# Trunk of gated token-mixing, two gated FFNs and windowed attention with norms

A Trainium2 kernel in raw Bass, and a series of changes to it. Each change is traced through the code, then its result is given.

The kernel runs five instruction streams over activations held in SBUF: SP loads inputs and weight units, Pool splits weights into high and low parts, PE multiplies, ACT applies table functions and makes high parts, and DVE makes low parts and residual sums. Each stage is a `repeat` loop with a peeled first and last trip: four `v_block` trips, eight gated token-mixing groups, eleven FFN chunks, eight attention head pairs and eleven more FFN chunks. Attention runs twenty software-pipelined steps per pair, with three slots for `prob` and its row statistics and a row maximum subtracted before `Exp`. Projection and output results go through shared PSUM banks in an order fixed by `plan`, counted by `p_done` on PE's side and `p_read` on DVE's. Counting semaphores with computed thresholds order every exchange between engines and DMAs.

## The inputs

The reference program's inputs, by name, type and shape:

~~~text
x: float32 [1, 1024, 1024]
norm_mix_g: float32 [2, 1024]
norm_ffn_g: float32 [2, 1024]
final_g: float32 [1024]
a_w_in: float32 [1, 1024, 4096]
a_v_gain: float32 [1, 2048]
a_w_s: float32 [1, 8, 128, 128]
a_b_s: float32 [1, 8, 128]
a_w_out: float32 [1, 2048, 1024]
b_w_qkv: float32 [1, 1024, 3072]
b_rel_bias: float32 [1, 16, 192]
b_w_out: float32 [1, 1024, 1024]
ffn_w_gate: float32 [2, 1024, 2816]
ffn_w_up: float32 [2, 1024, 2816]
ffn_w_down: float32 [2, 2816, 1024]
~~~

## The kernel

This version passes the check below. Parts that the changes do not touch are left out, as marked.

~~~python
from contextlib import ExitStack
import concourse.bass as bass
from concourse import mybir
F32 = mybir.dt.float32
F32R = mybir.dt.float32r
ALU = mybir.AluOpType
ACT = mybir.ActivationFunctionType
P = 128
SEQ = 1024
D = 1024
KT = D // P
HALF = SEQ // 2
NH2 = SEQ // HALF
UNIT = 1024
CHUNK = 64
EPS = 1e-6
GMLP = 2 * D
GROUPS = 8
GDIM = GMLP // GROUPS
BLOCKS = SEQ // P
CB = GMLP // 512
HEADS = 16
HD = D // HEADS
PAIRS = HEADS // 2
LEFT = 8 * CHUNK // P
WIN = (LEFT + 1) * P
N_REL = 192
SHIFT = P
SPLIT = 512 - SHIFT
REV = WIN + P - 1
MASKED = -1e30
D_FF = 2816
CHUNKS = D_FF // (2 * P)
Y_DVE = 5
RAW = 2
RING = 6
U_V = CB * 4
U_G = GROUPS * 4
U_F = CHUNKS * 6
U_B = PAIRS * 4
B_V, B_G = 0, U_V
B_F1 = B_G + U_G
B_B = B_F1 + U_F
B_F2 = B_B + U_B
UNITS = B_F2 + U_F
def ge(eng, sem, value):
    if isinstance(value, int) and value <= 0:
        return
    eng.wait_ge(sem, value)
def repeat(eng, n, body):
    body(0, True, False)
    with eng.Fori(1, n - 1) as it:
        body(it, False, False)
    body(n - 1, False, True)
def trunk(nc, x_t, gains, v_gain, w_s_t, b_s, rel_rev, ident_d, w_units, out_t):
    v_scratch = nc.dram_tensor("v_scratch", [BLOCKS, P, GMLP], F32).ap()
    rel_scratch_t = nc.dram_tensor("rel_scratch", [HEADS, REV], F32)
    rel_scratch = rel_scratch_t.ap()
    with ExitStack() as ctx:
        def sb(name, shape, dt=F32, at=ctx):
            return at.enter_context(nc.sbuf_tensor(name, shape, dt))
        def sem(name):
            return ctx.enter_context(nc.semaphore(name))
        bank = [ctx.enter_context(nc.psum_tensor(f"bank{i}", [P, 512], F32)) for i in range(4)]
        scores = ctx.enter_context(nc.psum_tensor("scores", [P, 1024], F32))
        probs_t = ctx.enter_context(nc.psum_tensor("probs_t", [P, 1024], F32))
# ... lines 67 to 159 left out
        y_out = sem("y_out")
        def r32(ap):
            return ap.bitcast(F32)
        def toks(h):
            return slice(h * HALF, (h + 1) * HALF)
        NORMS = ["load", "G", "F1", "B", "F2"]
# ... lines 166 to 174 left out
        def sums(n, h):
            return atmp[0] if (n, h) == (3, 0) else acc
        def square_buffer(n, h, k):
            return atmp[1 if (n, h) == (3, 0) else k % 2]
        def mean_bank(n, h):
            return bank[4 + h] if NORMS[n] in ("load", "B") else bank[4 * h]
        def out_events(name, lo, hi):
            return [((name, n), n % 2) for n in range(lo, hi)]
# ... lines 183 to 191 left out
            else:
                order[pair] += out_events("out0", 0, KT) + [(("out1", n), 2 + n % 2) for n in range(KT)]
        plan = [(pair, event, b) for pair in order for event, b in order[pair]]
        number = {(pair, event): n for n, (pair, event, b) in enumerate(plan)}
        before = {(pair, event): max([m for m in range(n) if plan[m][2] == b], default=-1)
                  for n, (pair, event, b) in enumerate(plan)}
        bank_of = {(pair, event): bank[b] for pair, event, b in plan}
        P_BODY = len(order[1])
        def by_pair(table, it, event):
            if isinstance(it, int):
                return table[it, event]
            assert all(table[pair, event] == table[1, event] + (pair - 1) * P_BODY for pair in range(1, PAIRS - 1))
            return it * P_BODY + (table[1, event] - P_BODY)
        def p_number(it, what, i=0):
            return by_pair(number, it, (what, i))
        def p_bank(it, what, i=0):
            return bank_of[it if isinstance(it, int) else 1, (what, i)]
        V_1 = {0: (0, 1, 2), 1: (3, 4, 5, 6), 2: (7,)}
        OUT1P = {3: (0, 1), 4: (2,), 5: (3, 4), 6: (5,), 7: (6, 7)}
        OUT0 = {13: (0, 1), 14: (2,), 15: (3,), 16: (4,), 17: (5,), 18: (6,), 19: (7,)}
        NEXT_Q = [{8: (0,), 9: (1, 2), 11: (3, 4), 13: (5, 6), 14: (7,)}, {16: (0,), 17: (1, 2), 18: (3, 4), 19: (5,)}]
        LAG = 3
        STEPS = 16 + LAG + 1
        def step(s):
            return 2 * (s // 4) + s % 2, s % 4 // 2
        def window(s):
            return max(0, LEFT - step(s)[0]) * P
        def pt_tiles(pt, s):
            return pt[s // 2 % 2][:, s % 2 * (WIN // P) + window(s) // P:(s % 2 + 1) * (WIN // P), :]
        def flipped(ap):
            return ap.rearrange("p (t c) -> p t c", c=P)[:, :, ::-1]
        def tiled(ap):
            return ap.rearrange("p (t c) -> p t c", c=P)
        def rows_of(head):
            return slice(head * HD, (head + 1) * HD)
        def v2_part(h, lo):
            quarters = v2[:, 4 * h:4 * h + 4, :, :].rearrange("p t a (b c) -> p t (a b) c", c=HD)
            return quarters[:, :, 1:3, :] if lo else quarters[:, :, 0::3, :]
        def by_head(ap):
            return ap[:, :].rearrange("p (t a c) -> p t a c", t=4, a=2)
        block = ctx.enter_context(nc.Block())
        @block.sync
        def _(sp):
            def unit(u, r, split):
                ge(sp, w_split, split)
                src = w_units[u] if isinstance(u, int) else w_units[bass.ds(u, 1), :, :].rearrange("u p n -> (u p) n")
                sp.dma_start(raw[r][:, :], src).then_inc(raw_in[r], 16)
            def load_x(h):
                for k in range(KT):
                    sp.dma_start(x[:, k, toks(h)], x_t[k][:, toks(h)]).then_inc(x_in[h][k], 16)
# ... lines 242 to 257 left out
            for k in [0, 1, 5, 2, 3, 6, 4, 7]:
# ... lines 259 to 262 left out
                sp.dma_start(out_t[k][:, toks(1)], x[:, k, toks(1)]).then_inc(y_out, 16)
            sp.wait_ge(y_out, 16 * NH2 * KT)
        @block.gpsimd
        def _(pool):
            def split(u, r, loads, slot):
# ... lines 268 to 271 left out
                pool.tensor_tensor(w_lo[slot][:, :], raw[r][:, :], r32(w_hi[slot][:, :]),
                                   ALU.subtract).then_inc(w_split, 1)
            def units(base, count, per, used, peeled=1):
                def one(it):
                    for s in range(per):
                        used(it, s)
                        split(it * per + (base + s), (base + s) % RAW,
                              it * (16 * per // RAW) + 16 * ((base + s) // RAW + 1), s)
# ... lines 280 to 283 left out
            def used_v(it, s):
                if s < 3:
                    ge(pool, v_used, it * 3 + (s - 2))
                else:
                    ge(pool, v_done, it * 8)
# ... lines 289 to 325 left out
            for h, tiles in ((0, range(KT)), (1, range(Y_DVE, KT))):
                pool.wait_ge(sq_done, 8 * (NH2 * 4 + h) + 8)
                for k in tiles:
                    pool.tensor_scalar(x[:, k, toks(h)], x[:, k, toks(h)], gain[:, 4, k:k + 1], None, ALU.mult
                                       ).then_inc(y_gained, 1)
                pool.wait_ge(rstd_done, 2 * (NH2 * 4 + h) + 2)
                for k in tiles:
                    scaled += 1
# ... lines 334 to 336 left out
        def _(pe):
# ... lines 338 to 344 left out
            def w(slot, lo, hi):
                return w_hi[slot][:, lo:hi], w_lo[slot][:, lo:hi]
            def hn(k, sl):
                return hn_hi[:, k, sl], hn_lo[:, k, sl]
# ... lines 349 to 358 left out
            def mean(n, h):
                pe.wait_ge(acc_done, 7 * (NH2 * n + h) + 7)
                pe.matmul(mean_bank(n, h)[:, :], ones[:, :], sums(n, h)[:, :], start=True, stop=True).then_inc(mean_done, 1)
            def v_block(it, first, last):
# ... lines 363 to 378 left out
                def make(j):
                    h, f = divmod(j, 2)
                    ge(pe, s.full, it * 4 + (j - 1))
                    event(it, h, f, s, hooks.get(j, ()))
# ... lines 383 to 413 left out
                    def mean_0():
                        pe.wait_ge(s.full, it * 4 + 3)
                        mean(norm + 1, 0)
# ... lines 417 to 419 left out
            def gmlp_event(it, h, f, s, hooks):
                def u(f):
                    pe.wait_ge(v_gelu, (CB - 1) * BLOCKS + 2 * f + 2)
                    project([bank[2 * f + 1][:, :]], f, it * 4 + (B_G + f), h, 0, None, hooks)
# ... lines 424 to 426 left out
                elif f == 0:
                    u(0)
                    u(1)
                pe.wait_ge(vs_lo, it * 8 + (4 * h + 4))
                pe.wait_ge(ws_lo_done, it + 1)
                ch = slice(f * P, (f + 1) * P)
# ... lines 433 to 435 left out
            def ffn_event(u0, norm):
                def event(it, h, f, s, hooks):
                    project([bank[2 * f][:, :], bank[2 * f + 1][:, :]], 2 * f, it * 6 + (u0 + 2 * f), h, norm, s.mm, hooks)
                return event
            def fill(it, what, i=0):
                ge(pe, p_read, by_pair(before, it, (what, i)) + 1)
                return p_bank(it, what, i)
# ... lines 443 to 448 left out
            def out_product(it, name, n, slot):
                out = fill(it, name, n)
                if name == "out1p":
                    pe.wait_ge(o_lo_done, it * 2)
                product(out[:, :], w(slot, n * P, (n + 1) * P), (o_hi[:, :], o_lo[:, :]), True, True, p_done)
# ... lines 454 to 468 left out
            def transpose_probs(it, s):
                i = step(s)[0]
                pe.wait_ge(normed, it * 16 + (s + 1))
                ge(pe, pt_lo_done, it * 16 + s)
                for j in range(max(0, LEFT - i), LEFT + 1):
                    t = pe.transpose(probs_t[:, j * P:(j + 1) * P], prob[s % 3][:, j * P:(j + 1) * P], ident[:, :])
                t.then_inc(t_done, 1)
            def values(it, c):
                i, head = step(2 * c)
                pe.wait_ge(p_read, p_number(it, "vt", (i + 1) // 4) + 1)
                pe.wait_ge(pt_lo_done, it * 16 + (2 * c + 2))
                if c % 2 == 0:
                    ge(pe, o_added, it * 8 + c)
                both = [(key, 0, 2) for key in range(max(0, i - LEFT + 1), i + 1)]
                for key, q, n in both + ([(i - LEFT, 0, 1)] if i >= LEFT else []) + [(i + 1, 1, 1)]:
                    tiles = WIN // P
                    at = q * tiles + key - (i + q - LEFT)
                    cols = slice((2 * head + q) * P, (2 * head + q + n) * P)
                    out = bank[3][:, cols]
                    if n == 2:
                        out = tiled(out)
                    parts = [pt[c % 2][:, at:at + tiles:tiles - 1, :] if n == 2 else pt[c % 2][:, at, :]
                             for pt in (pt_hi, pt_lo)]
                    pe.matmul(out, v2[:, key, head, :], parts[0], start=head == 0 and key == both[0][0] and n == 2, stop=False)
                    mm = pe.matmul(out, v2[:, key, head, :], parts[1], start=False, stop=head == 1 and q == 1)
                    if q == 1:
                        mm.then_inc(pv_done, 1)
            def attention(it, first, last):
# ... lines 497 to 501 left out
                else:
                    for what, slot in (("k", 1), ("v", 2)):
                        for h in range(NH2 if what == "k" else 1):
                            for k in range(KT):
                                part(it, what, h, k, u + slot, slot)
                for m in range(STEPS):
                    if m < 16:
                        scores_of(it, m)
                    if 0 <= m - LAG < 16:
                        transpose_probs(it, m - LAG)
                    for k in V_1.get(m, ()):
                        part(it, "v", 1, k, u + 2, 2)
                    if m in (1, 3):
                        h = m // 2
                        pe.wait_ge(p_read, p_number(it, "v", h) + 1)
                        out = fill(it, "vt", h)
                        for t in range(4):
                            tr = pe.transpose(out[:, t * P:(t + 1) * P], atmp[h][:, t * P:(t + 1) * P], ident[:, :])
                        tr.then_inc(p_done, 1)
                    for h in range(NH2 if not last else 0):
                        for k in NEXT_Q[h].get(m, ()):
                            part(it, "q", h, k, u + 3, 3)
                    if m >= 5 and m % 2 == 1:
                        values(it, (m - 5) // 2)
                    for n in OUT1P.get(m, ()) if not first else ():
                        out_product(it, "out1p", n, 0)
                    for n in OUT0.get(m, ()):
                        if n == 0:
                            pe.wait_ge(w_split, (u + (3 if last else 4)) * 2 + 2)
                            pe.wait_ge(o_lo_done, it * 2 + 1)
                        out_product(it, "out0", n, 3 if last else 0)
                if not last:
                    for k in range(6, KT):
                        part(it, "q", 1, k, u + 3, 3)
                    return
                pe.wait_ge(o_lo_done, it * 2 + 2)
                for n in range(KT):
                    out_product(it, "out1", n, 3)
                    if n == 1:
                        mean(3, 0)
            pe.wait_ge(small_in, 48)
            pe.wait_ge(consts, 1)
            mean(0, 0)
            repeat(pe, CB, v_block)
            def gmlp(it, first, last):
                hidden("G", B_G, 4, it, last, 0, gmlp_event, y_hi, y_lo, {})
            repeat(pe, GROUPS, gmlp)
            def ffn1(it, first, last):
                hooks = {1: ((1, lambda: mean(1, 1)),)} if first else {}
                hidden("F1", B_F1, 6, it, last, 1, ffn_event(B_F1, 1), h_hi, h_lo, hooks)
# ... lines 552 to 555 left out
                def hook():
                    mean(3, 1)
                def banks_free():
                    pe.wait_ge(p_read, p_number(PAIRS - 1, "out1", 7) + 1)
# ... lines 560 to 564 left out
        def _(act):
            def square(n, h, k):
                x_final(act, n, h, k)
                halves = NH2 * n + h
                if k == 0:
                    ge(act, mean_done, halves)
                    dst = sums(n, h)
                else:
                    ge(act, acc_done, 7 * halves + max(0, k - (1 if (n, h) == (3, 0) else 2)))
                    dst = square_buffer(n, h, k)
                act.activation(dst[:, :], x[:, k, toks(h)], ACT.Square).then_inc(sq_done, 1)
            def std(n, h):
                act.wait_ge(mean_done, NH2 * n + h + 1)
                act.activation(rstd[h][:, :], mean_bank(n, h)[:, :], ACT.Sqrt, bias=eps[:, 0:1]).then_inc(std_done, 1)
            def squares(n, h, lo=0):
                for k in range(lo, KT):
                    square(n, h, k)
            def hi_tiles(n, h, lo=0, hi=KT):
                for k in range(lo, hi if n < 4 else 0):
                    act.wait_ge(hn_full, 16 * n + 8 * h + k + 1)
                    act.activation(hn_hi[:, k, toks(h)], full[k % 2][:, :], ACT.Copy).then_inc(hn_hi_done, 1)
            def last_half(n, event_3):
                squares(n, 0)
                if n == 1:
                    event_3()
                std(n, 0)
                if n > 1:
                    event_3()
                hi_tiles(n, 0)
                squares(n, 1)
                std(n, 1)
            vst = [atmp[0], atmp[1], full[0], full[1]]
            def v_block(it, first, last):
                for t in range(BLOCKS):
                    r = t % 4
                    act.wait_ge(v_done, it * 8 + (t + 1))
                    ge(act, v_ssq, it * 8 + (t - 3))
                    if not (first and t < 4):
                        act.wait_ge(v_out[r], it * 32 + 16 * (t // 4))
                    act.activation(vst[r][:, :], bank[t][:, :], ACT.Gelu_apprx_tanh).then_inc(v_gelu, 1)
# ... lines 605 to 607 left out
                    act.dma_start(dst, vst[r][:, :]).then_inc(v_out[r], 16)
            def load_v(g, h):
                cols = slice(g * GDIM, (g + 1) * GDIM) if isinstance(g, int) else bass.ds(g * GDIM, GDIM)
                act.dma_start(v_raw[h][:, :, :], v_scratch[4 * h:4 * h + 4, :, cols].rearrange("t p n -> p t n")
                              ).then_inc(v_in[h], 16)
            def load_ws(g):
                if isinstance(g, int):
                    w_src, b_src = w_s_t[g], b_s[g:g + 1, :]
                else:
                    w_src = w_s_t[bass.ds(g, 1), :, :].rearrange("g q p -> (g q) p")
                    b_src = b_s[bass.ds(g, 1), :]
                act.dma_start(ws_raw[:, :], w_src).then_inc(ws_in, 16)
                act.dma_start(bs[:, :], b_src.broadcast_to([P, P])).then_inc(ws_in, 16)
            def hi_of_event(s, it, j, dst):
                act.wait_ge(s.full, it * 4 + (j + 1))
                h, f = divmod(j, 2)
                act.activation(dst[:, f, toks(h)], full[f][:, :], ACT.Copy).then_inc(s.hi, 1)
            def v_his(it, h):
                act.wait_ge(v_in[h], (it + 1) * 16)
                ge(act, hid["G"].mm, it * 4 + (2 * h - 2))
                for t in range(4):
                    act.activation(v_hi[h][:, t, :], v_raw[h][:, t, :], ACT.Copy,
                                   scale=rv[:, 4 * h + t:4 * h + t + 1]).then_inc(vs_hi, 1)
            def gmlp(it, first, last):
                s = hid["G"]
                if not last:
                    for h in range(NH2):
                        act.wait_ge(vs_lo, it * 8 + (4 * h + 4))
                        load_v(it + 1, h)
                act.wait_ge(ws_masked, it + 1)
                ge(act, s.mm, it * 4)
                act.activation(ws_hi[:, :], ws_raw[:, :], ACT.Copy).then_inc(ws_hi_done, 1)
                def event(j):
                    f = j % 2
                    act.wait_ge(s.mm, it * 4 + (j + 1))
                    act.activation(atmp[f][:, :], bank[2 * f + 1][:, :], ACT.Gelu_apprx_tanh).then_inc(s.act, 1)
                    hi_of_event(s, it, j, y_hi)
                    if f == 1 and not last:
                        v_his(it + 1, j // 2)
                for j in range(3):
                    event(j)
                if last:
                    last_half(1, lambda: event(3))
                    return
                event(3)
                act.wait_ge(ws_lo_done, it + 1)
                load_ws(it + 1)
            def ffn(name, n):
                def one(it, first, last):
                    s = hid[name]
                    def event(j):
                        f = j % 2
                        act.wait_ge(s.mm, it * 4 + (j + 1))
                        act.activation(atmp[f][:, :], bank[2 * f][:, :], ACT.Silu).then_inc(s.act, 1)
                        hi_of_event(s, it, j, h_hi)
                    for j in range(4):
                        if last and j == 3:
                            last_half(n, lambda: event(3))
                        else:
                            event(j)
                        if first and j == 0:
                            hi_tiles(n - 1, 1)
                return one
            def load_bias(pair):
                act.dma_start(bias[:, :, :], bass.AP(rel_scratch_t, pair * (2 * REV), [[1, P], [REV, 2], [1, WIN]])
                              ).then_inc(bias_in, 16)
            def p_hi_part(it, what, i, dst, src=None, scale=1.0):
                act.wait_ge(p_done, p_number(it, what, i) + 1)
                act.activation(dst, src if src is not None else p_bank(it, what, i)[:, :], ACT.Copy,
                               scale=scale).then_inc(p_hi, 1)
            def attention(it, first, last):
                def query_hi(it, h, name="q"):
                    act.wait_ge(p_done, p_number(it, name, h) + 1)
                    for head in range(2):
                        op = act.activation(flipped(q2[rows_of(head), head, toks(h)]),
                                            tiled(p_bank(it, name, h)[rows_of(head), :]), ACT.Copy, scale=HD ** -0.5)
                    op.then_inc(p_hi, 1)
                def key_hi(h):
                    act.wait_ge(p_done, p_number(it, "k", h) + 1)
                    for to in range(2):
                        for head in range(2):
                            op = act.activation(k2_hi[rows_of(head if to == 0 else 1 - head), head, toks(h)],
                                                p_bank(it, "k", h)[rows_of(head), :], ACT.Copy)
                    op.then_inc(p_hi, 1)
                def o_move(tiles):
                    act.wait_ge(pv_done, it * 8 + (2 * tiles + 2))
                    ge(act, o_added, it * 8 + 2 * tiles)
                    for head in range(2):
                        act.activation(o_side[rows_of(head), :], bank[3][rows_of(1 - head), head * 2 * P:(head + 1) * 2 * P],
                                       ACT.Copy).then_inc(o_moved, 1)
                if first:
                    load_bias(0)
                    query_hi(-1, 0)
                    key_hi(0)
                    hi_tiles(2, 1)
                    query_hi(0, 1, "q first")
                else:
                    key_hi(0)
                key_hi(1)
                for m in range(STEPS):
                    if 0 <= m - 1 < 16:
                        s = m - 1
                        off = window(s)
                        c = slice(s % 3, s % 3 + 1)
                        act.wait_ge(neg_done, it * 16 + (s + 1))
                        act.activation(prob[s % 3][:, off:], prob[s % 3][:, off:], ACT.Exp, bias=negmax[:, c],
                                       accum_out=rowsum[:, c]).then_inc(exp_done, 1)
                    if 0 <= m - LAG < 16:
                        s = m - LAG
                        act.wait_ge(t_done, it * 16 + (s + 1))
                        ge(act, pv_done, it * 8 + (s // 2 - 1))
                        act.activation(pt_tiles(pt_hi, s), tiled(probs_t[:, window(s):WIN]), ACT.Copy
                                       ).then_inc(pt_hi_done, 1)
                    if 0 <= m - 2 < 16:
                        s = m - 2
                        c = slice(s % 3, s % 3 + 1)
                        act.wait_ge(inv_done, it * 16 + (s + 1))
                        act.activation(prob[s % 3][:, window(s):], prob[s % 3][:, window(s):], ACT.Copy,
                                       scale=rowinv[:, c]).then_inc(normed, 1)
                    if m in (1, 3):
                        p_hi_part(it, "vt", m // 2, v2_part(m // 2, False), by_head(p_bank(it, "vt", m // 2)))
                    if m == 16 and not last:
                        load_bias(it + 1)
                    if m in (8, 12, 16, 19):
                        o_move((m - 7) // 4)
                    if m in (12, 19):
                        act.wait_ge(o_added, it * 8 + (4 if m == 12 else 8))
                        if m == 19 or not first:
                            act.wait_ge(p_done, p_number(it, "out0" if m == 19 else "out1p", 7) + 1)
                        act.activation(flipped(o_hi[:, :]), tiled(o_full[:, :]), ACT.Copy).then_inc(o_hi_done, 1)
                    if m == 14 and not last:
                        query_hi(it, 0)
                    if m >= 13 and last:
                        square(3, 0, m - 13)
                if not last:
                    query_hi(it, 1)
                else:
                    squares(3, 0, 7)
                    std(3, 0)
                    hi_tiles(3, 0)
                    squares(3, 1)
                    std(3, 1)
            act.wait_ge(consts, 1)
            for h in range(NH2):
                squares(0, h)
                std(0, h)
                hi_tiles(0, h)
            act.wait_ge(hn_done, 16)
            repeat(act, CB, v_block)
            act.wait_ge(v_sum, CB)
            act.activation(rv[:, :], ssq[:, :], ACT.Sqrt, bias=eps[:, 0:1], scale=1.0 / GMLP).then_inc(rv_std, 1)
            for r in range(4):
                act.wait_ge(v_out[r], 2 * CB * 16)
            act.wait_ge(rel_out, 16)
            for h in range(NH2):
                load_v(0, h)
            load_ws(0)
            act.wait_ge(rv_done, 1)
            for h in range(NH2):
                v_his(0, h)
            repeat(act, GROUPS, gmlp)
            repeat(act, CHUNKS, ffn("F1", 2))
# ... lines 770 to 772 left out
        def _(dve):
            def add_squares(n, h, k):
                base = 7 * (NH2 * n + h)
                dve.wait_ge(sq_done, 8 * (NH2 * n + h) + k + 1)
                ge(dve, acc_done, base + k - 1)
                dve.tensor_tensor(sums(n, h)[:, :], sums(n, h)[:, :], square_buffer(n, h, k)[:, :],
                                  ALU.add).then_inc(acc_done, 1)
            def inverse(n, h, between=lambda: None):
                dve.wait_ge(std_done, NH2 * n + h + 1)
                for piece in range(2):
                    cols = slice(piece * HALF // 2, (piece + 1) * HALF // 2)
                    dve.reciprocal(rstd[h][:, cols], rstd[h][:, cols]).then_inc(rstd_done, 1)
                    if piece == 0:
                        between()
                dve.wait_ge(rstd_done, 2 * (NH2 * n + h) + 2)
            def tile_full(n, h, k):
                e = 16 * n + 8 * h + k
# ... lines 790 to 793 left out
            def tile_lo(n, h, k):
                dve.wait_ge(hn_hi_done, 16 * n + 8 * h + k + 1)
                dve.tensor_tensor(hn_lo[:, k, toks(h)], full[k % 2][:, :], r32(hn_hi[:, k, toks(h)]),
                                  ALU.subtract).then_inc(hn_done, 1)
            def tiles(n, h):
                for k in range(KT + 1):
# ... lines 800 to 815 left out
            def last_half(s, it, n, add, event_3):
                sum_squares(n, 0, lambda k: add(0, k))
                if n == 1:
                    event_3()
                    inverse(n, 0, lambda: add(1, 0))
                    add(1, 1)
                else:
                    inverse(n, 0)
                    event_3()
                if n == 4:
                    sum_squares(4, 1, lambda k: add(1, k))
                    inverse(4, 1)
                    return
                dve.wait_ge(s.lo, it * 4 + 4)
                ops = tile_ops(n, 0)
                for k in range(KT):
                    ops[k]()
                    if n > 1 or k > 1:
                        add(1, k)
                for op in ops[KT:]:
                    op()
                sum_squares(n, 1)
                inverse(n, 1)
# ... lines 839 to 849 left out
            def split_product(s, it, j, lo, hi_part, in1, up):
# ... lines 851 to 854 left out
                dve.tensor_tensor(lo[:, f, toks(h)], full[f][:, :], r32(hi_part[:, f, toks(h)]),
                                  ALU.subtract).then_inc(s.lo, 1)
            def adds(s, it):
                def add(h, n):
                    d = 8 * h + n
                    dve.wait_ge(s.down, it * 16 + (d + 1))
                    dve.tensor_tensor(x[:, n, toks(h)], bank[4 + d % 4][:, :], x[:, n, toks(h)],
                                      ALU.add).then_inc(s.added, 1)
                return add
            def all_adds(s, it):
                add = adds(s, it)
                for h in range(NH2):
                    for k in range(KT):
                        add(h, k)
            def v_los(it, h, tiles):
                for t in tiles:
                    dve.wait_ge(vs_hi, it * 8 + (4 * h + t + 1))
                    dve.scalar_tensor_tensor(v_lo[h][:, t, :], v_raw[h][:, t, :], rv[:, 4 * h + t:4 * h + t + 1],
                                             r32(v_hi[h][:, t, :]), ALU.mult, ALU.subtract).then_inc(vs_lo, 1)
            def gmlp(it, first, last):
                s = hid["G"]
                dve.wait_ge(ws_in, (it + 1) * 32)
                dve.memset(ws_raw[CHUNK:P, 0:CHUNK], 0.0).then_inc(ws_masked, 1)
                dve.wait_ge(ws_hi_done, it + 1)
                dve.tensor_tensor(ws_lo[:, :], ws_raw[:, :], r32(ws_hi[:, :]), ALU.subtract).then_inc(ws_lo_done, 1)
                def event(j):
                    f = j % 2
                    dve.wait_ge(s.mm, it * 4 + (j + 1))
                    ge(dve, s.full, it * 4 + j)
                    g_col = vgain[:, 2 * it + f:2 * it + f + 1] if isinstance(it, int) else vgain[:, bass.ds(it * 2 + f, 1)]
                    dve.scalar_tensor_tensor(tiled(mixed[:, :]), tiled(bank[2 * f][:, :]), g_col,
                                             bs[:, None, :].broadcast_to([P, 4, P]), ALU.mult, ALU.add).then_inc(mix_done, 1)
                    dve.wait_ge(mix_done, it * 4 + (j + 1))
                    dve.wait_ge(s.act, it * 4 + (j + 1))
                    split_product(s, it, j, y_lo, y_hi, atmp[f][:, :], mixed[:, :])
# ... lines 890 to 904 left out
            def ffn(name, n):
                def one(it, first, last):
                    s = hid[name]
                    def event(j):
                        f = j % 2
                        dve.wait_ge(s.act, it * 4 + (j + 1))
                        split_product(s, it, j, h_lo, h_hi, atmp[f][:, :], bank[2 * f + 1][:, :])
                    for j in range(3):
                        event(j)
                        if first and j == 0:
                            dve.wait_ge(s.lo, 1)
                            tiles(n - 1, 1)
                            dve.wait_ge(hn_done, 16 * n)
                    if last:
                        last_half(s, it, n, adds(s, it), lambda: event(3))
                        if n == 4:
                            for k in range(Y_DVE):
                                dve.scalar_tensor_tensor(x[:, k, toks(1)], x[:, k, toks(1)], gain[:, 4, k:k + 1],
                                                         rstd[1][:, :], ALU.mult, ALU.mult).then_inc(y_full, 1)
                    else:
                        event(3)
                        all_adds(s, it)
                return one
            def p_lo_part(it, what, i, number, dst, hi_part, src=None):
                src = src if src is not None else p_bank(it, what, i)[:, :]
                dve.wait_ge(p_hi, it * 6 + (2 + number))
                dve.tensor_tensor(dst, src, hi_part, ALU.subtract).then_inc(p_read, 1)
            def query_lo(it, h, name="q", number=None):
                dve.wait_ge(p_hi, it * 6 + (2 + 5 + h) if number is None else number)
                for head in range(2):
                    op = dve.scalar_tensor_tensor(flipped(q2[rows_of(1 - head), head, toks(h)]),
                                                  tiled(p_bank(it, name, h)[rows_of(head), :]), HD ** -0.5,
                                                  flipped(r32(q2[rows_of(head), head, toks(h)])), ALU.mult, ALU.subtract)
                op.then_inc(p_read, 1)
            def mask_bias(it):
                dve.wait_ge(bias_in, (it + 1) * 16)
                dve.memset(bias[CHUNK:P, :, WIN - CHUNK:WIN], MASKED).then_inc(bias_masked, 1)
                dve.memset(bias[0:CHUNK, :, 0:CHUNK], MASKED).then_inc(bias_masked, 1)
            def attention(it, first, last):
                def out_add(name, h, n):
                    dve.wait_ge(p_done, p_number(it, name, n) + 1)
                    dve.tensor_tensor(x[:, n, toks(h)], p_bank(it, name, n)[:, :], x[:, n, toks(h)],
                                      ALU.add).then_inc(p_read, 1)
                def v_copy(h):
                    dve.wait_ge(p_done, p_number(it, "v", h) + 1)
                    dve.tensor_copy(atmp[h][:, :], p_bank(it, "v", h)[:, :]).then_inc(p_read, 1)
                def keys_lo(h, number):
                    dve.wait_ge(p_hi, it * 6 + (2 + number))
                    for head in range(2):
                        rows = rows_of(head)
                        op = dve.tensor_tensor(k2_lo[rows, head, toks(h)], p_bank(it, "k", h)[rows, :],
                                               r32(k2_hi[rows, head, toks(h)]), ALU.subtract)
                    op.then_inc(p_read, 1)
                def o_add(tiles):
                    ge(dve, o_hi_done, it * 2 + tiles // 2)
                    dve.wait_ge(o_moved, it * 8 + (2 * tiles + 2))
                    for head in range(2):
                        rows = rows_of(head)
                        dve.tensor_tensor(o_full[rows, tiles % 2 * 2 * P:(tiles % 2 + 1) * 2 * P],
                                          bank[3][rows, head * 2 * P:(head + 1) * 2 * P], o_side[rows, :],
                                          ALU.add).then_inc(o_added, 1)
                if first:
                    query_lo(-1, 0, "q", 1)
                    keys_lo(0, 0)
                    v_copy(0)
                    tiles(2, 1)
                    query_lo(0, 1, "q first", 3)
                    keys_lo(1, 2)
                    for head in range(2):
                        dve.memset(r32(k2_lo[rows_of(1 - head), head, :]), 0.0).then_inc(k2_zero, 1)
                    mask_bias(0)
                else:
                    for h in range(NH2):
                        keys_lo(h, 1 + h)
                    v_copy(0)
                for m in range(STEPS):
                    if 0 <= m - 2 < 16:
                        s = m - 2
                        c = slice(s % 3, s % 3 + 1)
                        dve.wait_ge(exp_done, it * 16 + (s + 1))
                        dve.reciprocal(rowinv[:, c], rowsum[:, c]).then_inc(inv_done, 1)
                    if m < 16:
                        off = window(m)
                        c = slice(m % 3, m % 3 + 1)
                        dve.wait_ge(qk_done, it * 16 + (m + 1))
                        if m == 0:
                            dve.wait_ge(bias_masked, it * 2 + 2)
                        ge(dve, t_done, it * 16 + (m - 2))
                        dve.sem_inc(step_begun)
                        dve.tensor_tensor_reduce(prob[m % 3][:, off:], scores[:, SHIFT + off:SHIFT + WIN],
                                                 bias[:, step(m)[1], off:], 1.0, -3.0e38, ALU.add, ALU.max,
                                                 rowmax[:, c]).then_inc(biased, 1)
                        dve.wait_ge(biased, it * 16 + (m + 1))
                        dve.tensor_scalar(negmax[:, c], rowmax[:, c], -1.0, None, ALU.mult).then_inc(neg_done, 1)
                    if 0 <= m - LAG < 16:
                        s = m - LAG
                        dve.wait_ge(pt_hi_done, it * 16 + (s + 1))
                        dve.tensor_tensor(pt_tiles(pt_lo, s), tiled(probs_t[:, window(s):WIN]),
                                          r32(pt_tiles(pt_hi, s)), ALU.subtract).then_inc(pt_lo_done, 1)
                    if m >= 15 and last:
                        add_squares(3, 0, m - 14)
                    if m in (2, 3):
                        h = m - 2
                        p_lo_part(it, "vt", h, 3 + h, v2_part(h, True), r32(v2_part(h, False)),
                                  by_head(p_bank(it, "vt", h)))
                    if m == 2:
                        v_copy(1)
                    if m == 14 and not last:
                        query_lo(it, 0)
                    for n in OUT1P.get(m, ()) if not first else ():
                        out_add("out1p", 1, n)
                    if m in (8, 12, 16, 19):
                        o_add((m - 7) // 4)
                    if m in (12, 19):
                        dve.wait_ge(o_hi_done, it * 2 + (1 if m == 12 else 2))
                        dve.tensor_tensor(flipped(o_lo[:, :]), tiled(o_full[:, :]), flipped(r32(o_hi[:, :])),
                                          ALU.subtract).then_inc(o_lo_done, 1)
                    for n in OUT0.get(m, ()):
                        out_add("out0", 0, n)
                if not last:
                    mask_bias(it + 1)
                    query_lo(it, 1)
                    return
                for k in (6, 7):
                    add_squares(3, 0, k)
                for k in range(2):
                    out_add("out1", 1, k)
                inverse(3, 0)
                ops = tile_ops(3, 0)
                for k in range(2, KT):
                    ops.pop(0)()
                    out_add("out1", 1, k)
                for op in ops:
                    op()
                sum_squares(3, 1)
                inverse(3, 1)
# ... lines 1041 to 1045 left out
            dve.wait_ge(rel_in, 16)
            lead = WIN - P - 1
            dve.tensor_copy(rel_pad[:, 0:lead], rel[:, 0:1].broadcast_to([HEADS, lead])).then_inc(rel_padded, 1)
            dve.tensor_copy(rel_pad[:, lead:lead + N_REL], rel).then_inc(rel_padded, 1)
            dve.tensor_copy(rel_pad[:, lead + N_REL:], rel[:, N_REL - 1:N_REL].broadcast_to([HEADS, REV - lead - N_REL])
                            ).then_inc(rel_padded, 1)
            dve.wait_ge(small_in, 48)
            for h in range(NH2):
                if h == 1:
                    sum_squares(0, 1)
# ... lines 1056 to 1058 left out
            dve.wait_ge(rv_std, 1)
            dve.reciprocal(rv[:, :], rv[:, :]).then_inc(rv_done, 1)
            dve.wait_ge(rv_done, 1)
            for h in range(NH2):
                v_los(0, h, range(4))
            repeat(dve, GROUPS, gmlp)
# ... lines 1065 to 1067 left out
def kernel(x, norm_mix_g, norm_ffn_g, final_g, a_w_in, a_v_gain, a_w_s, a_b_s, a_w_out, b_w_qkv, b_rel_bias,
# ... lines 1069 to 1072 left out
    def tile_of(w, n):
        return w[:, n * P:(n + 1) * P].reshape(KT, P, P).transpose(1, 0, 2).reshape(P, UNIT)
    def rows_of(w, n):
        return w[n * P:(n + 1) * P, :]
# ... lines 1077 to 1081 left out
    def put(unit):
        nonlocal at
        units[at] = unit
        at += 1
# ... lines 1086 to 1092 left out
    def ffn(i):
        for c in range(CHUNKS):
            for f in (2 * c, 2 * c + 1):
                put(tile_of(gate[i], f)), put(tile_of(up[i], f))
            put(rows_of(down[i], 2 * c)), put(rows_of(down[i], 2 * c + 1))
# ... lines 1098 to 1118 left out
    ins = [nc.dram_tensor(name + "_in", t.shape, F32, kind="ExternalInput").ap() for name, t in arrays.items()]
    out = nc.dram_tensor("out_t", (KT, P, SEQ), F32, kind="ExternalOutput").ap()
# ... lines 1121 to 1124 left out
~~~

## The check

Each version is built for the chip and then run in the instruction-level simulator with its race detector on. The run must end, and the outputs must be finite and agree with the reference within bounds. A version can fail by a data race (a PSUM bank conflict among them), a semaphore race, a deadlock, NaN or inf, wrong values, a read of memory that it has not written, or a refusal by the build. The simulator fills memory that was never written with NaN and refuses most reads of bytes that still belong to an earlier tile.

## Change 1, to the kernel above

~~~diff
--- before.py
+++ after.py
@@ -207,9 +207,10 @@
         def p_bank(it, what, i=0):
             return bank_of[it if isinstance(it, int) else 1, (what, i)]
         V_1 = {0: (0, 1, 2), 1: (3, 4, 5, 6), 2: (7,)}
-        OUT1P = {3: (0, 1), 4: (2,), 5: (3, 4), 6: (5,), 7: (6, 7)}
-        OUT0 = {13: (0, 1), 14: (2,), 15: (3,), 16: (4,), 17: (5,), 18: (6,), 19: (7,)}
-        NEXT_Q = [{8: (0,), 9: (1, 2), 11: (3, 4), 13: (5, 6), 14: (7,)}, {16: (0,), 17: (1, 2), 18: (3, 4), 19: (5,)}]
+        OUT1P = {3: (0,), 4: (1, 2), 5: (3,), 6: (4, 5), 7: (6,), 8: (7,)}
+        OUT0 = {13: (0,), 14: (1,), 16: (2, 3), 17: (4,), 18: (5,), 19: (6, 7)}
+        OUT0_LAST = {13: (0, 1), 14: (2,), 15: (3,), 16: (4,), 17: (5,), 18: (6,), 19: (7,)}
+        NEXT_Q = [{8: (0,), 10: (1, 2), 12: (3, 4), 13: (5,), 14: (6,), 15: (7,)}, {17: (0, 1), 18: (2, 3), 19: (4, 5)}]
         LAG = 3
         STEPS = 16 + LAG + 1
         def step(s):
@@ -525,7 +526,7 @@
                         values(it, (m - 5) // 2)
                     for n in OUT1P.get(m, ()) if not first else ():
                         out_product(it, "out1p", n, 0)
-                    for n in OUT0.get(m, ()):
+                    for n in (OUT0_LAST if last else OUT0).get(m, ()):
                         if n == 0:
                             pe.wait_ge(w_split, (u + (3 if last else 4)) * 2 + 2)
                             pe.wait_ge(o_lo_done, it * 2 + 1)
@@ -735,7 +736,7 @@
                         if m == 19 or not first:
                             act.wait_ge(p_done, p_number(it, "out0" if m == 19 else "out1p", 7) + 1)
                         act.activation(flipped(o_hi[:, :]), tiled(o_full[:, :]), ACT.Copy).then_inc(o_hi_done, 1)
-                    if m == 14 and not last:
+                    if m == 16 and not last:
                         query_hi(it, 0)
                     if m >= 13 and last:
                         square(3, 0, m - 13)
@@ -977,39 +978,39 @@
                     for h in range(NH2):
                         keys_lo(h, 1 + h)
                     v_copy(0)
-                for m in range(STEPS):
+                for m in range(19):
+                    if 0 <= m - 1 < 16:
+                        s = m - 1
+                        c = slice(s % 2, s % 2 + 1)
+                        dve.wait_ge(exp_done, it * 16 + (s + 1))
+                        dve.reciprocal(rowinv[:, c], rowsum[:, c]).then_inc(inv_done, 1)
                     if 0 <= m - 2 < 16:
                         s = m - 2
-                        c = slice(s % 3, s % 3 + 1)
-                        dve.wait_ge(exp_done, it * 16 + (s + 1))
-                        dve.reciprocal(rowinv[:, c], rowsum[:, c]).then_inc(inv_done, 1)
+                        dve.wait_ge(pt_hi_done, it * 16 + (s + 1))
+                        dve.tensor_tensor(pt_tiles(pt_lo, s), tiled(probs_t[:, window(s):WIN]),
+                                          r32(pt_tiles(pt_hi, s)), ALU.subtract).then_inc(pt_lo_done, 1)
                     if m < 16:
                         off = window(m)
-                        c = slice(m % 3, m % 3 + 1)
+                        c = slice(m % 2, m % 2 + 1)
                         dve.wait_ge(qk_done, it * 16 + (m + 1))
                         if m == 0:
                             dve.wait_ge(bias_masked, it * 2 + 2)
-                        ge(dve, t_done, it * 16 + (m - 2))
+                        ge(dve, t_done, it * 16 + (m - 1))
                         dve.sem_inc(step_begun)
-                        dve.tensor_tensor_reduce(prob[m % 3][:, off:], scores[:, SHIFT + off:SHIFT + WIN],
+                        dve.tensor_tensor_reduce(prob[m % 2][:, off:], scores[:, SHIFT + off:SHIFT + WIN],
                                                  bias[:, step(m)[1], off:], 1.0, -3.0e38, ALU.add, ALU.max,
                                                  rowmax[:, c]).then_inc(biased, 1)
                         dve.wait_ge(biased, it * 16 + (m + 1))
                         dve.tensor_scalar(negmax[:, c], rowmax[:, c], -1.0, None, ALU.mult).then_inc(neg_done, 1)
-                    if 0 <= m - LAG < 16:
-                        s = m - LAG
-                        dve.wait_ge(pt_hi_done, it * 16 + (s + 1))
-                        dve.tensor_tensor(pt_tiles(pt_lo, s), tiled(probs_t[:, window(s):WIN]),
-                                          r32(pt_tiles(pt_hi, s)), ALU.subtract).then_inc(pt_lo_done, 1)
-                    if m >= 15 and last:
-                        add_squares(3, 0, m - 14)
+                    if m >= 14 and last:
+                        add_squares(3, 0, m - 13)
                     if m in (2, 3):
                         h = m - 2
                         p_lo_part(it, "vt", h, 3 + h, v2_part(h, True), r32(v2_part(h, False)),
                                   by_head(p_bank(it, "vt", h)))
                     if m == 2:
                         v_copy(1)
-                    if m == 14 and not last:
+                    if m == 16 and not last:
                         query_lo(it, 0)
                     for n in OUT1P.get(m, ()) if not first else ():
                         out_add("out1p", 1, n)
@@ -1019,7 +1020,7 @@
                         dve.wait_ge(o_hi_done, it * 2 + (1 if m == 12 else 2))
                         dve.tensor_tensor(flipped(o_lo[:, :]), tiled(o_full[:, :]), flipped(r32(o_hi[:, :])),
                                           ALU.subtract).then_inc(o_lo_done, 1)
-                    for n in OUT0.get(m, ()):
+                    for n in (OUT0_LAST if last else OUT0).get(m, ()):
                         out_add("out0", 0, n)
                 if not last:
                     mask_bias(it + 1)
~~~

This change respaces `OUT1P`, `OUT0` and `NEXT_Q`, adds `OUT0_LAST`, moves `query_hi` and `query_lo` to step 16, and gives DVE's attention loop 19 steps, shorter lags and two-slot indexing. Two things are to be checked: whether DVE, ACT and PE address the same slot of `prob`, `negmax`, `rowsum` and `rowinv` at each step, and whether DVE still performs everything scheduled for step 19.

DVE now indexes with `s % 2` and `m % 2`, while ACT's `Exp` and normalising copy and PE's `transpose_probs` keep `s % 3`. The indices agree at steps 0 and 1 and part at step 2, where DVE would write `prob[0]` and ACT would read `prob[2]`. `range(19)` ends at 18, so `o_add(3)`, the second `o_lo` split and step 19's `out0` adds vanish, while ACT still waits for `o_added` at `it * 8 + 8`. Both are faults, but both lie beyond a point that DVE does not pass.

That point is the shortened lag. At `m = 2` DVE takes `s = m - 2 = 0` and waits for `pt_hi_done` 1, in front of step 2's `tensor_tensor_reduce`. `biased` and `neg_done` therefore stand at 2.

ACT raises `pt_hi_done` for `s = 0` at `m = 3`, since its lag is still `LAG`. Ahead of it in that step is `Exp` for `s = 2`, which waits for `neg_done` 3. That increment follows DVE's step 2 reduction. DVE waits for ACT, ACT waits for DVE, and both queues are in order: deadlock.

Verdict: it deadlocks.

Result: the version deadlocked.

~~~text
DeadlockException: Deadlock detected!
simulate(): machine quiescent with 24 timeline(s) still parked — deadlock:
  core 0 I-3748: parked on DeviceAcquire { device: Engine { engine: PE, component: WAIT_STAGE }, role: OTHER, parts: DeviceParts { mask: 65535, mode: 0 } }
  core 0 I-3748: parked on SemWait { wait: SyncWait { sync_type: semaphore, id: 179, ant_name: Some("biased"), wait_mode: sem_ge_imm, wait_value: Some(3), wait_reg: None }, receive_overhead_ns: 29 }
  core 0 I-3749: parked on DeviceAcquire { device: Engine { engine: PE, component: WAIT_STAGE }, role: OTHER, parts: DeviceParts { mask: 65535, mode: 0 } }
  core 0 I-3751: parked on DeviceAcquire { device: Engine { engine: PE, component: WAIT_STAGE }, role: OTHER, parts: DeviceParts { mask: 65535, mode: 0 } }
[cut]
~~~

## Change 2, to the kernel above

~~~diff
--- before.py
+++ after.py
@@ -208,7 +208,7 @@
             return bank_of[it if isinstance(it, int) else 1, (what, i)]
         V_1 = {0: (0, 1, 2), 1: (3, 4, 5, 6), 2: (7,)}
         OUT1P = {3: (0, 1), 4: (2,), 5: (3, 4), 6: (5,), 7: (6, 7)}
-        OUT0 = {13: (0, 1), 14: (2,), 15: (3,), 16: (4,), 17: (5,), 18: (6,), 19: (7,)}
+        OUT0 = {12: (0,), 13: (1,), 14: (2,), 15: (3,), 16: (4,), 17: (5,), 18: (6,), 19: (7,)}
         NEXT_Q = [{8: (0,), 9: (1, 2), 11: (3, 4), 13: (5, 6), 14: (7,)}, {16: (0,), 17: (1, 2), 18: (3, 4), 19: (5,)}]
         LAG = 3
         STEPS = 16 + LAG + 1
@@ -728,10 +728,10 @@
                         p_hi_part(it, "vt", m // 2, v2_part(m // 2, False), by_head(p_bank(it, "vt", m // 2)))
                     if m == 16 and not last:
                         load_bias(it + 1)
-                    if m in (8, 12, 16, 19):
+                    if m in (7, 11, 15, 19):
                         o_move((m - 7) // 4)
-                    if m in (12, 19):
-                        act.wait_ge(o_added, it * 8 + (4 if m == 12 else 8))
+                    if m in (11, 19):
+                        act.wait_ge(o_added, it * 8 + (4 if m == 11 else 8))
                         if m == 19 or not first:
                             act.wait_ge(p_done, p_number(it, "out0" if m == 19 else "out1p", 7) + 1)
                         act.activation(flipped(o_hi[:, :]), tiled(o_full[:, :]), ACT.Copy).then_inc(o_hi_done, 1)
@@ -1013,10 +1013,10 @@
                         query_lo(it, 0)
                     for n in OUT1P.get(m, ()) if not first else ():
                         out_add("out1p", 1, n)
-                    if m in (8, 12, 16, 19):
+                    if m in (7, 11, 15, 19):
                         o_add((m - 7) // 4)
-                    if m in (12, 19):
-                        dve.wait_ge(o_hi_done, it * 2 + (1 if m == 12 else 2))
+                    if m in (11, 19):
+                        dve.wait_ge(o_hi_done, it * 2 + (1 if m == 11 else 2))
                         dve.tensor_tensor(flipped(o_lo[:, :]), tiled(o_full[:, :]), flipped(r32(o_hi[:, :])),
                                           ALU.subtract).then_inc(o_lo_done, 1)
                     for n in OUT0.get(m, ()):
~~~

This change moves the first three `o_move`/`o_add` pairs and the first `o_hi`/`o_lo` split one step earlier, and starts `OUT0` at step 12. Two things are to be checked: whether ACT's `pv_done` wait in `o_move` can be met by `values` in the same step without a cycle, and whether the `out0` and `q` events keep the `p_done` and `p_read` order that `plan` numbers.

`values(it, c)` runs on PE at steps 5, 7, ..., 19 and raises `pv_done` once per call. `o_move(0)` at step 7 needs 2, which `values(it, 1)` supplies in step 7. That call waits for `pt_lo_done` 4, raised by DVE at step 6, and PE's transpose ahead of it needs `normed` 5, raised by ACT at step 6. Steps 11 and 15 have the same form: `pv_done` 4 and 6, on `pt_lo_done` 8 and 12 from DVE's steps 10 and 14. At step 11 ACT moves, DVE adds, ACT then sees `o_added` 4 and writes `o_hi`, and DVE writes `o_lo`. PE's first `out0` at step 12 follows `o_lo_done`.

`plan` is built above `OUT0`, so its numbers stay. The old table completes `out0` 0 and 1 at step 13, then at step 14 the last `q` part and `out0` 2. The new one completes `out0` 0 at 12, 1 at 13, then `q` and 2 at 14. DVE adds 0 at 12 and 1 at 13, and at 14 runs `query_lo` before adding 2. Both engines keep the sequence 0, 1, `q`, 2.

Verdict: it passes the check.

Result: the version passed the check.

## Change 3, to the kernel above

~~~diff
--- before.py
+++ after.py
@@ -207,9 +207,9 @@
         def p_bank(it, what, i=0):
             return bank_of[it if isinstance(it, int) else 1, (what, i)]
         V_1 = {0: (0, 1, 2), 1: (3, 4, 5, 6), 2: (7,)}
-        OUT1P = {3: (0, 1), 4: (2,), 5: (3, 4), 6: (5,), 7: (6, 7)}
-        OUT0 = {13: (0, 1), 14: (2,), 15: (3,), 16: (4,), 17: (5,), 18: (6,), 19: (7,)}
-        NEXT_Q = [{8: (0,), 9: (1, 2), 11: (3, 4), 13: (5, 6), 14: (7,)}, {16: (0,), 17: (1, 2), 18: (3, 4), 19: (5,)}]
+        OUT1P = {3: (0,), 4: (1, 2), 5: (3,), 6: (4, 5), 7: (6,), 8: (7,)}
+        OUT0 = {13: (0,), 14: (1,), 15: (2,), 16: (3, 4), 17: (5,), 18: (6,), 19: (7,)}
+        NEXT_Q = [{8: (0,), 10: (1, 2), 12: (3, 4), 13: (5,), 14: (6,), 15: (7,)}, {17: (0, 1), 18: (2, 3), 19: (4, 5)}]
         LAG = 3
         STEPS = 16 + LAG + 1
         def step(s):
@@ -735,7 +735,7 @@
                         if m == 19 or not first:
                             act.wait_ge(p_done, p_number(it, "out0" if m == 19 else "out1p", 7) + 1)
                         act.activation(flipped(o_hi[:, :]), tiled(o_full[:, :]), ACT.Copy).then_inc(o_hi_done, 1)
-                    if m == 14 and not last:
+                    if m == 16 and not last:
                         query_hi(it, 0)
                     if m >= 13 and last:
                         square(3, 0, m - 13)
@@ -1009,7 +1009,7 @@
                                   by_head(p_bank(it, "vt", h)))
                     if m == 2:
                         v_copy(1)
-                    if m == 14 and not last:
+                    if m == 16 and not last:
                         query_lo(it, 0)
                     for n in OUT1P.get(m, ()) if not first else ():
                         out_add("out1p", 1, n)
~~~

This change respaces the `OUT1P`, `OUT0` and `NEXT_Q` tables and moves `query_hi(it, 0)` and `query_lo(it, 0)` from step 14 to step 16. Two things are to be checked: whether DVE's `p_read` increments from `out_add` and `query_lo` come in the order that `plan` numbers, and whether the half of `q2` written at step 16 is no longer read by the current pair's scores.

PE completes `out0` 0 at step 13, 1 at step 14, then at step 15 the `q` of half 0 and `out0` 2. The old tables gave the same sequence, and `plan`, built above them, numbers it. DVE adds `out0` 2 at step 15 and runs `query_lo` at step 16, so two `p_read` increments are swapped. Only between them does the count reach `q`'s number with `q` still unread, which exposes only a refill of `q`'s bank. That bank is not 0 or 1, which `out0` uses while `q` accumulates from step 8. The next `q` parts start at step 17, behind `out0` 4 of step 16. `out0` 4 refills bank 0 and waits for the number of `out0` 2, a count reached only after `query_lo` as well. `query_lo` needs only ACT's `query_hi`, so no circle forms.

`step(s)` gives tile `2 * (s // 4) + s % 2`, so half 0 belongs to steps 0 to 7. ACT's step 16 opens with `Exp` for `s = 15`, waiting for `neg_done` at `it * 16 + 16`, which DVE raises after `qk_done` reached that number. All sixteen score products are finished before `query_hi` writes `q2`, and `query_lo` waits for `p_hi` from it.

Verdict: it passes the check.

Result: the version passed the check.

## Change 4, on top of change 3

~~~diff
--- before.py
+++ after.py
@@ -208,7 +208,8 @@
             return bank_of[it if isinstance(it, int) else 1, (what, i)]
         V_1 = {0: (0, 1, 2), 1: (3, 4, 5, 6), 2: (7,)}
         OUT1P = {3: (0,), 4: (1, 2), 5: (3,), 6: (4, 5), 7: (6,), 8: (7,)}
-        OUT0 = {13: (0,), 14: (1,), 15: (2,), 16: (3, 4), 17: (5,), 18: (6,), 19: (7,)}
+        OUT0 = {13: (0,), 14: (1,), 16: (2, 3), 17: (4,), 18: (5,), 19: (6, 7)}
+        OUT0_LAST = {13: (0, 1), 14: (2,), 15: (3,), 16: (4,), 17: (5,), 18: (6,), 19: (7,)}
         NEXT_Q = [{8: (0,), 10: (1, 2), 12: (3, 4), 13: (5,), 14: (6,), 15: (7,)}, {17: (0, 1), 18: (2, 3), 19: (4, 5)}]
         LAG = 3
         STEPS = 16 + LAG + 1
@@ -525,7 +526,7 @@
                         values(it, (m - 5) // 2)
                     for n in OUT1P.get(m, ()) if not first else ():
                         out_product(it, "out1p", n, 0)
-                    for n in OUT0.get(m, ()):
+                    for n in (OUT0_LAST if last else OUT0).get(m, ()):
                         if n == 0:
                             pe.wait_ge(w_split, (u + (3 if last else 4)) * 2 + 2)
                             pe.wait_ge(o_lo_done, it * 2 + 1)
@@ -1019,7 +1020,7 @@
                         dve.wait_ge(o_hi_done, it * 2 + (1 if m == 12 else 2))
                         dve.tensor_tensor(flipped(o_lo[:, :]), tiled(o_full[:, :]), flipped(r32(o_hi[:, :])),
                                           ALU.subtract).then_inc(o_lo_done, 1)
-                    for n in OUT0.get(m, ()):
+                    for n in (OUT0_LAST if last else OUT0).get(m, ()):
                         out_add("out0", 0, n)
                 if not last:
                     mask_bias(it + 1)
~~~

This change moves some `OUT0` products to later steps and gives the last pair its own table, `OUT0_LAST`, on PE and DVE. Two things are to be checked: whether PE's completions and DVE's `p_read` increments around `query_lo(it, 0)` both follow the order of `plan`, and whether in the last pair each `x` tile is final when ACT's `square(3, 0, m - 13)` reads it, without a circular wait.

For a pair that is not the last, PE completes `out0` 0 at step 13, 1 at 14, the `q` part `k = 7` at 15, and `out0` 2 and 3 at 16. The Trainium skill's page "TensorE: Matmul & The Clock Gate" states that matmuls complete in program order, so `p_done` counts 0, 1, `q`, 2, the completion order that the unchanged `plan` numbers. DVE adds 0 at 13 and 1 at 14; at 16 `query_lo` stands above the `out0` loop, then 2 and 3 follow. `p_read` now has the same sequence. At step 19 `out0` 6 and 7 refill banks 0 and 1, freed by DVE's adds of 4 at step 17 and 5 at step 18.

In the last pair both engines pick `OUT0_LAST`, since `repeat` hands `last` to each. DVE adds tile 0 at step 13 and tile k at step `12 + k` for k from 1. ACT squares tile k at step `13 + k` for k up to 6, and tile 7 behind the loop. Tile 0 alone shares a step, and `square` is the final operation of ACT's step, so DVE's step 13 needs only ACT work issued ahead of it. Every other tile is added one step early, so no circle closes.

Verdict: it passes the check.

Result: the version passed the check.
